# RWKV chunk products: one key matmul against kappa and rho held side by side, paired PSUM banks, and a moved slab boundary

A Trainium2 kernel in raw Bass, reviewed for correctness before it was run.

## The reference

~~~python
import numpy as np
import jax
import jax.numpy as jnp
from jax import lax
D_MODEL = 2048
BATCH = 1
SEQ = 256
DEPTH = 2
CHUNK = 64
RET_WIDTH = D_MODEL // 2
RET_HEADS = 4
RET_HEAD_DIM = RET_WIDTH // RET_HEADS
ROPE_BASE = 10000.0
RET_GN_EPS = 1e-5
RWKV_WIDTH = D_MODEL - RET_WIDTH
RWKV_HEAD_DIM = 64
RWKV_HEADS = RWKV_WIDTH // RWKV_HEAD_DIM
RWKV_LN_EPS = 64e-5
def _rwkv_lora_rank(mult, power):
    return max(32, int(round(mult * RWKV_WIDTH ** power / 32)) * 32)
DECAY_RANK = _rwkv_lora_rank(1.8, 0.5)
ICLR_RANK = _rwkv_lora_rank(1.8, 0.5)
VRES_RANK = _rwkv_lora_rank(1.3, 0.5)
GATE_RANK = _rwkv_lora_rank(0.6, 0.8)
RET_IN = 4 * RET_WIDTH
RWKV_IN = 3 * RWKV_WIDTH + DECAY_RANK + ICLR_RANK + GATE_RANK
EVEN_IN = RET_IN + RWKV_IN
LRU_WIDTH = D_MODEL
LRU_BLOCK = 256
LRU_BLOCKS = LRU_WIDTH // LRU_BLOCK
CONV_WIDTH = 4
LRU_C = 8.0
D_FF = 4 * D_MODEL
NORM_EPS = 1e-6
N_EVEN = (DEPTH + 1) // 2
N_ODD = DEPTH // 2
kernel_name = 'hybrid_retention_rwkv7_rglru_trunk'
def _rmsnorm(x, g):
    x32 = x.astype(jnp.float32)
    y = x32 * lax.rsqrt(jnp.mean(x32 * x32, axis=-1, keepdims=True) + NORM_EPS)
    return (y * g.astype(jnp.float32)).astype(x.dtype)
def _head_norm(y, eps):
    mu = jnp.mean(y, axis=-1, keepdims=True)
    var = jnp.mean(jnp.square(y - mu), axis=-1, keepdims=True)
    return (y - mu) * lax.rsqrt(var + eps)
def _split(z, sizes):
    return jnp.split(z, np.cumsum(sizes)[:-1].tolist(), axis=-1)
def _time_shift(z):
    return jnp.pad(z, ((0, 0), (1, 0), (0, 0)))[:, :-1]
def _rotary(t):
    T, d = t.shape[1], t.shape[-1]
    inv = 1.0 / (ROPE_BASE ** (jnp.arange(0, d, 2, dtype=jnp.float32) / d))
    ang = jnp.arange(T, dtype=jnp.float32)[:, None] * inv[None, :]
    cos = jnp.cos(ang)[None, :, None, :]
    sin = jnp.sin(ang)[None, :, None, :]
    t1, t2 = jnp.split(t, 2, axis=-1)
    return jnp.concatenate([t1 * cos - t2 * sin, t2 * cos + t1 * sin], axis=-1)
def _to_chunks(t):
    B, T, H, d = t.shape
    return t.reshape(B, T // CHUNK, CHUNK, H, d).transpose(1, 0, 3, 2, 4)
def _from_chunks(t):
    Nc, B, H, C, d = t.shape
    return t.transpose(1, 0, 3, 2, 4).reshape(B, Nc * C, H, d)
def _retention(q, k, v):
    B, _, H, dk = q.shape
    dv = v.shape[-1]
    log_g = jnp.log1p(-jnp.exp2(-5.0 - jnp.arange(H, dtype=jnp.float32)))
    pos = jnp.arange(CHUNK, dtype=jnp.float32)
    intra_decay = jnp.exp(log_g[:, None, None] * jnp.abs(pos[:, None] - pos[None, :]))
    q_decay = jnp.exp(log_g[:, None] * (pos + 1.0))[:, :, None]
    k_decay = jnp.exp(log_g[:, None] * (CHUNK - 1.0 - pos))[:, :, None]
    chunk_decay = jnp.exp(log_g * CHUNK)[:, None, None]
    def step(state, qkv):
        qc, kc, vc = qkv
        scores = jnp.einsum('bhnd,bhmd->bhnm', qc, kc) * intra_decay
        out = (jnp.einsum('bhnm,bhme->bhne', scores, vc)
               + jnp.einsum('bhnd,bhde->bhne', qc * q_decay, state))
        state = state * chunk_decay + jnp.einsum('bhmd,bhme->bhde', kc * k_decay, vc)
        return state, out
    s0 = jnp.zeros((B, H, dk, dv), jnp.float32)
    _, out = lax.scan(step, s0, (_to_chunks(q), _to_chunks(k), _to_chunks(v)))
    return _from_chunks(out)
def _rwkv7_scan(r, w, k, v, kk, a):
    B, T, H, N = r.shape
    def step(S, inp):
        r_t, w_t, k_t, v_t, kk_t, a_t = inp
        sa = jnp.einsum('bhvk,bhk->bhv', S, kk_t)
        S = (S * w_t[:, :, None, :]
             - jnp.einsum('bhv,bhk->bhvk', sa, kk_t * a_t)
             + jnp.einsum('bhv,bhk->bhvk', v_t, k_t))
        return S, jnp.einsum('bhvk,bhk->bhv', S, r_t)
    tm = lambda t: jnp.moveaxis(t, 1, 0)
    s0 = jnp.zeros((B, H, N, N), jnp.float32)
    _, y = lax.scan(step, s0, (tm(r), tm(w), tm(k), tm(v), tm(kk), tm(a)))
    return jnp.moveaxis(y, 0, 1)
def _even_mixer(h, w_in, w_out, mu, w0, w2, a0, a2, g2, k_k, k_a, r_k, lnx_w, lnx_b,
                v_first, v_res):
    B, T, _ = h.shape
    heads = lambda t, n: t.reshape(B, T, n, -1)
    z = (h @ w_in).astype(jnp.float32)
    z_ret, z_rw = z[..., :RET_IN], z[..., RET_IN:]
    q, k, v, g = _split(z_ret, [RET_WIDTH] * 4)
    q = _rotary(heads(q, RET_HEADS))
    k = _rotary(heads(k, RET_HEADS)) * (RET_HEAD_DIM ** -0.5)
    y_ret = _head_norm(_retention(q, k, heads(v, RET_HEADS)), RET_GN_EPS)
    out_ret = jax.nn.silu(g) * y_ret.reshape(B, T, RET_WIDTH)
    zs = z_rw + mu * (_time_shift(z_rw) - z_rw)
    r, kr, vr, wl, al, gl = _split(zs, [RWKV_WIDTH] * 3 + [DECAY_RANK, ICLR_RANK, GATE_RANK])
    decay = jnp.exp(-jnp.exp(-jax.nn.softplus(-(w0 + jnp.tanh(wl) @ w2)) - 0.5))
    iclr = jax.nn.sigmoid(a0 + al @ a2)
    gate = jax.nn.sigmoid(gl) @ g2
    if v_res is None:
        v_first = vr
    else:
        v0, v1, v2 = v_res
        vr = vr + (v_first - vr) * jax.nn.sigmoid(v0 + (vr @ v1) @ v2)
    kk = heads(kr * k_k, RWKV_HEADS)
    kk = kk / jnp.maximum(jnp.linalg.norm(kk, axis=-1, keepdims=True), 1e-12)
    kr = kr * (1.0 + (iclr - 1.0) * k_a)
    rh, kh, vh, wh, ah = [heads(t, RWKV_HEADS) for t in (r, kr, vr, decay, iclr)]
    y_rw = _rwkv7_scan(rh, wh, kh, vh, kk, ah)
    y_rw = _head_norm(y_rw, RWKV_LN_EPS).reshape(B, T, RWKV_WIDTH) * lnx_w + lnx_b
    bonus = (jnp.sum(rh * kh * r_k, axis=-1, keepdims=True) * vh).reshape(B, T, RWKV_WIDTH)
    out_rw = (y_rw + bonus) * gate
    mixed = jnp.concatenate([out_ret, out_rw], axis=-1).astype(h.dtype) @ w_out
    return mixed, v_first
def _linear_combine(left, right):
    a_l, b_l = left
    a_r, b_r = right
    return a_l * a_r, a_r * b_l + b_r
def _odd_mixer(h, w_in, conv_w, conv_b, gx_w, gx_b, ga_w, ga_b, lam, w_out):
    B, T, _ = h.shape
    z = (h @ w_in).astype(jnp.float32)
    y_br, x_br = jnp.split(z, 2, axis=-1)
    y_br = jax.nn.gelu(y_br, approximate=True)
    x_br = lax.conv_general_dilated(
        x_br, conv_w.astype(jnp.float32)[:, None, :], window_strides=(1,),
        padding=[(CONV_WIDTH - 1, 0)], dimension_numbers=('NWC', 'WIO', 'NWC'),
        feature_group_count=LRU_WIDTH) + conv_b
    xb = x_br.reshape(B, T, LRU_BLOCKS, LRU_BLOCK)
    gate_x = jax.nn.sigmoid(jnp.einsum('btni,nij->btnj', xb, gx_w).reshape(B, T, LRU_WIDTH) + gx_b)
    gate_a = jax.nn.sigmoid(jnp.einsum('btni,nij->btnj', xb, ga_w).reshape(B, T, LRU_WIDTH) + ga_b)
    log_a = -LRU_C * gate_a * jax.nn.softplus(-lam)
    a = jnp.exp(log_a)
    b = x_br * gate_x * jnp.sqrt(-jnp.expm1(2.0 * log_a))
    _, hs = lax.associative_scan(_linear_combine, (a, b), axis=1)
    return (y_br * hs).astype(h.dtype) @ w_out
def _sq_relu_mlp(h, w1, w2):
    return jnp.square(jax.nn.relu(h @ w1)) @ w2
def setup_inputs(seed: int = 0) -> dict:
    key = jax.random.key(seed)
    ks = iter(jax.random.split(key, 48))
    f32 = jnp.float32
    def normal(shape, scale):
        return jax.random.normal(next(ks), shape, f32) * scale
    def uniform(shape, lo, hi):
        return jax.random.uniform(next(ks), shape, f32, lo, hi)
    def gain(shape):
        return 1.0 + normal(shape, 0.02)
    NE1 = N_EVEN - 1
    ramp = jnp.linspace(0.0, 1.0, RWKV_WIDTH, dtype=f32)
    s = uniform((N_ODD, LRU_WIDTH), 0.9, 0.999) ** (1.0 / LRU_C)
    return {
        'x': normal((BATCH, SEQ, D_MODEL), 1.0),
        'ev_norm': gain((N_EVEN, D_MODEL)),
        'ev_w_in': normal((N_EVEN, D_MODEL, EVEN_IN), D_MODEL ** -0.5),
        'ev_w_out': normal((N_EVEN, RET_WIDTH + RWKV_WIDTH, D_MODEL), (RET_WIDTH + RWKV_WIDTH) ** -0.5),
        'rw_mu': uniform((N_EVEN, RWKV_IN), 0.2, 0.8),
        'rw_w0': -6.5 + 5.0 * ramp ** 0.85 + normal((N_EVEN, RWKV_WIDTH), 0.1),
        'rw_w2': normal((N_EVEN, DECAY_RANK, RWKV_WIDTH), 0.5 * DECAY_RANK ** -0.5),
        'rw_a0': normal((N_EVEN, RWKV_WIDTH), 0.1),
        'rw_a2': normal((N_EVEN, ICLR_RANK, RWKV_WIDTH), 0.5 * ICLR_RANK ** -0.5),
        'rw_g2': normal((N_EVEN, GATE_RANK, RWKV_WIDTH), GATE_RANK ** -0.5),
        'rw_k_k': 0.85 + normal((N_EVEN, RWKV_WIDTH), 0.02),
        'rw_k_a': 1.0 + normal((N_EVEN, RWKV_WIDTH), 0.02),
        'rw_r_k': -0.04 + normal((N_EVEN, RWKV_HEADS, RWKV_HEAD_DIM), 0.1),
        'rw_lnx_w': gain((N_EVEN, RWKV_WIDTH)),
        'rw_lnx_b': normal((N_EVEN, RWKV_WIDTH), 0.02),
        'rw_v0': 1.0 + normal((NE1, RWKV_WIDTH), 0.1),
        'rw_v1': normal((NE1, RWKV_WIDTH, VRES_RANK), RWKV_WIDTH ** -0.5),
        'rw_v2': normal((NE1, VRES_RANK, RWKV_WIDTH), 0.5 * VRES_RANK ** -0.5),
        'od_norm': gain((N_ODD, D_MODEL)),
        'od_w_in': normal((N_ODD, D_MODEL, 2 * LRU_WIDTH), D_MODEL ** -0.5),
        'od_conv_w': normal((N_ODD, CONV_WIDTH, LRU_WIDTH), CONV_WIDTH ** -0.5),
        'od_conv_b': normal((N_ODD, LRU_WIDTH), 0.02),
        'od_gx_w': normal((N_ODD, LRU_BLOCKS, LRU_BLOCK, LRU_BLOCK), LRU_BLOCK ** -0.5),
        'od_gx_b': normal((N_ODD, LRU_WIDTH), 0.02),
        'od_ga_w': normal((N_ODD, LRU_BLOCKS, LRU_BLOCK, LRU_BLOCK), LRU_BLOCK ** -0.5),
        'od_ga_b': normal((N_ODD, LRU_WIDTH), 0.02),
        'od_lam': jnp.log(s) - jnp.log1p(-s),
        'od_w_out': normal((N_ODD, LRU_WIDTH, D_MODEL), LRU_WIDTH ** -0.5),
        'ff_norm': gain((DEPTH, D_MODEL)),
        'ff_w1': normal((DEPTH, D_MODEL, D_FF), D_MODEL ** -0.5),
        'ff_w2': normal((DEPTH, D_FF, D_MODEL), D_FF ** -0.5),
        'final_norm': gain((D_MODEL,)),
    }
def reference(x, ev_norm, ev_w_in, ev_w_out, rw_mu, rw_w0, rw_w2, rw_a0, rw_a2, rw_g2,
              rw_k_k, rw_k_a, rw_r_k, rw_lnx_w, rw_lnx_b, rw_v0, rw_v1, rw_v2,
              od_norm, od_w_in, od_conv_w, od_conv_b, od_gx_w, od_gx_b, od_ga_w, od_ga_b,
              od_lam, od_w_out, ff_norm, ff_w1, ff_w2, final_norm):
    h = x
    v_first = None
    for layer in range(DEPTH):
        if layer % 2 == 0:
            e = layer // 2
            v_res = None if e == 0 else (rw_v0[e - 1], rw_v1[e - 1], rw_v2[e - 1])
            mix, v_first = _even_mixer(
                _rmsnorm(h, ev_norm[e]), ev_w_in[e], ev_w_out[e], rw_mu[e], rw_w0[e], rw_w2[e],
                rw_a0[e], rw_a2[e], rw_g2[e], rw_k_k[e], rw_k_a[e], rw_r_k[e],
                rw_lnx_w[e], rw_lnx_b[e], v_first, v_res)
        else:
            o = layer // 2
            mix = _odd_mixer(
                _rmsnorm(h, od_norm[o]), od_w_in[o], od_conv_w[o], od_conv_b[o],
                od_gx_w[o], od_gx_b[o], od_ga_w[o], od_ga_b[o], od_lam[o], od_w_out[o])
        h = h + mix
        h = h + _sq_relu_mlp(_rmsnorm(h, ff_norm[layer]), ff_w1[layer], ff_w2[layer])
    return _rmsnorm(h, final_norm)
_drawn_inputs = setup_inputs
def setup_inputs(seed=0):
    import zlib
    import numpy as np
    out = dict(_drawn_inputs(seed))
    spreads = {}
    factors = {'rw_w2': 4.131,
     'rw_a0': 3.375,
     'rw_k_k': 94.583,
     'rw_k_a': 6.277,
     'rw_lnx_w': 7.459,
     'rw_lnx_b': 5.472,
     'od_norm': 12.846,
     'od_gx_b': 25.037,
     'od_ga_b': 27.104,
     'final_norm': 23.826,
     'od_conv_b': 3.489,
     'ff_norm': 4.307}
    for name, (base, spread) in spreads.items():
        noise = np.random.default_rng([zlib.crc32(name.encode()), seed]).standard_normal(out[name].shape)
        drawn = base * np.exp(spread * noise) if base else spread * noise
        out[name] = jnp.asarray(drawn.astype(out[name].dtype))
    for name, factor in factors.items():
        out[name] = (out[name] * factor).astype(out[name].dtype)
    return out
~~~

## The kernel before

This version passed the check below.

Parts that the change does not touch are left out, as marked.

~~~python
from contextlib import ExitStack
import concourse.bass as bass
from concourse import mybir
ALU = mybir.AluOpType
ACT = mybir.ActivationFunctionType
AX_X = mybir.AxisListType.X
F32 = mybir.dt.float32
F32R = mybir.dt.float32r
P = 128
T = 256
HALVES = T // P
D = 2048
KT = D // P
WIDE = 512
UNITS = 8
KU = KT // UNITS
RING = 4
CHUNK = 64
NCHUNK = T // CHUNK
RET_W = 1024
RET_HEADS = 4
RW_BLOCKS = 8
LEVELS = 6
CONV = 4
SLAB = 212832
LORA_W = 288
FF = 8192
QUARTERS = FF // D
NORM_EPS = 1e-6
RET_EPS = 1e-5
RW_EPS = 64e-5
DECAY_C = 0.6065306597126334
LRU_C = 8.0
LRU_BLOCKS = 8
COLS = {}
# ... lines 36 to 39 left out
NPAR = sum(n for _, n in COLS.values())
CIDENT, CONES, CLEVEL, CSTRICT, CINCL, CSEG = 0, 128, 256, 256 + 128 * LEVELS, 384 + 128 * LEVELS, 448 + 128 * LEVELS
NCONST = CSEG + 256
def trunk(nc, x_in, params, consts, cossin, rdecay, ev_w_in, ev_w_out, rw_w2, rw_a2, rw_g2, od_w_in, gx_w, ga_w,
          od_w_out, ff_w1, ff_w2, final_norm, out):
    ctx = ExitStack()
    with ctx:
        def sb(name, shape, dt=F32, scope=ctx):
            return scope.enter_context(nc.sbuf_tensor(name, shape, dt))
        sems = {}
        def sem(name):
            if name not in sems:
                sems[name] = ctx.enter_context(nc.semaphore(name))
# ... lines 53 to 58 left out
        slab_start = -(-nc.sbuf_base // 32) * 32
        slab = sb("slab", [P, SLAB // 4])
        class Region:
            def __init__(self, at):
                self.at = at
            def __call__(self, name, shape, dt=F32):
                t = nc.alloc_sbuf_tensor_at(name, shape, dt, offset=slab_start + self.at)
                self.at += nbytes(shape)
                assert self.at <= SLAB, (name, self.at)
                return t
        lasting = Region(0)
        x = lasting("x", [P, HALVES, D])
        xT_hi = lasting("xT_hi", [P, KT, T], F32R)
        xT_lo = lasting("xT_lo", [P, KT, T], F32R)
        raw = lasting("raw", [P, RING, KU, WIDE])
        w_hi = lasting("w_hi", [P, RING, KU, WIDE], F32R)
        w_lo = lasting("w_lo", [P, RING, KU, WIDE], F32R)
        HALF = KT // 2 * T * 4
        low, shared_end = lasting.at, lasting.at + 93568
        lasting = Region(shared_end)
        par = lasting("par", [P, NPAR])
        con = lasting("con", [P, NCONST])
        ssq = lasting("ssq", [P, 4, HALVES])
        rstd = lasting("rstd", [P, HALVES])
        lam = lasting("lam", [P, 6, KT])
        stg = lasting("stg", [P, 2, HALVES, WIDE])
        junk = lasting("junk", [P, WIDE])
        ident = con[:, CIDENT:CIDENT + P]
        at_a = Region(low)
        hidA_hi, hidA_lo = (at_a(n, [P, KT // 2, T], F32R) for n in ("hidA_hi", "hidA_lo"))
        at_b = Region(low + 4 * HALF)
        hidB_hi, hidB_lo = (at_b(n, [P, KT // 2, T], F32R) for n in ("hidB_hi", "hidB_lo"))
        early = Region(low)
        ret_tok = early("ret_tok", [P, 8, HALVES, WIDE])
        z = early("z", [P, 3 * RW_BLOCKS, T])
        rw = Region(early.at)
        lora_in = rw("lora_in", [P, 4, T])
        lora_w = rw("lora_w", [P, 3, P])
        half_bias = rw("half_bias", [P, 2, RW_BLOCKS])
        rw_matrices = rw.at
        def diagonal(name):
            return rw(name, [P, NCHUNK, P])
        v_bd, beta_bd, key_bd, kappa_bd = (diagonal(n) for n in ("v_bd", "beta_bd", "key_bd", "kappa_bd"))
        v_tok, key_tok, beta_tok = (diagonal(n) for n in ("v_tok", "key_tok", "beta_tok"))
        level_a, inv_t, seen_v = (diagonal(n) for n in ("level_a", "inv_t", "seen_v"))
        seen_y = rw("seen_y", [P, 2, NCHUNK, CHUNK])
        state = rw("state", [P, 2, P])
        scaled, rhs_u, u_bd = (rw(n, [P, P]) for n in ("scaled", "rhs_u", "u_bd"))
        decay = rw("decay", [P, NCHUNK, CHUNK + 1])
        decay_end = rw("decay_end", [P, NCHUNK])
        extra = rw("extra", [P, 4, T])
        rt = Region(rw_matrices)
        qT, kT = rt("qT", [P, 8, T]), rt("kT", [P, 8, T])
        table_d = rt("table_d", [P, RET_HEADS, HALVES, T])
        scores = rt("scores", [P, 2, HALVES, T])
        rstat, rmean, rdev = (rw("rstat", [P, HALVES, 6]), rw("rmean", [P, RET_HEADS, HALVES, 2]),
                              rw("rdev", [P, RET_HEADS, HALVES]))
        od_a = Region(low)
        gate_a = od_a("gate_a", [P, KT, T])
        od_b = Region(low + 4 * HALF)
        gate_x = od_b("gate_x", [P, KT, T])
        x_rest = Region(low + 2 * HALF)
        conv = x_rest("conv", [P, KT, T])
        x_raw = od_b("x_raw", [P, KT, T + CONV - 1])
        gate_w = od_b("gate_w", [P, 2, 2, 2, T])
        gate_t = od_b("gate_t", [P, KT, T])
        acc = [ctx.enter_context(nc.psum_tensor(f"acc{i}", [P, WIDE], F32)) for i in range(4)]
        tp = [ctx.enter_context(nc.psum_tensor(f"tp{i}", [P, WIDE], F32)) for i in range(4)]
        def pcol(name, k):
            return par[:, COLS[name][0] + k:COLS[name][0] + k + 1]
        def xT(kt):
            return xT_hi[:, kt, :], xT_lo[:, kt, :]
        def hid(kt):
            a, b = (hidA_hi, hidA_lo) if kt < KT // 2 else (hidB_hi, hidB_lo)
            return a[:, kt % (KT // 2), :], b[:, kt % (KT // 2), :]
        raw_landed = [sem(f"raw_landed{i}") for i in range(RING)]
        hi_ready, lo_ready, unit_used = sem("hi_ready"), sem("lo_ready"), sem("unit_used")
        t_done = [sem("t_done0"), sem("t_done1")]
        x_landed = [sem(f"x_landed{k}") for k in range(4)]
        x_updated, ssq_done = sem("x_updated"), sem("ssq_done")
        stg_written, squared, t_hi, lhs_ready, z_ready = (sem("stg_written"), sem("squared"), sem("t_hi"),
                                                         sem("lhs_ready"), sem("z_ready"))
        var_ready, std_ready, rstd_ready = sem("var_ready"), sem("std_ready"), sem("rstd_ready")
        def wait_count(eng, s, value):
            if not isinstance(value, int) or value > 0:
                eng.wait_ge(s, value)
# ... lines 145 to 156 left out
        def multiply_part(pe, n, part, lhs, bank, wide=WIDE):
# ... lines 158 to 160 left out
            hi, lo = lhs(kt)
            o, tok = acc[2 * bank + h][:, 0:wide], slice(h * P, (h + 1) * P)
            wh, wl = w_hi[:, j % RING, kt % KU, 0:wide], w_lo[:, j % RING, kt % KU, 0:wide]
            nc.tensor.matmul(o, hi[:, tok], wh, start=(kt == 0), stop=False)
            nc.tensor.matmul(o, hi[:, tok], wl, start=False, stop=False)
            last = nc.tensor.matmul(o, lo[:, tok], wh, start=False, stop=(kt == KT - 1))
            if part % 4 == 3:
                last.then_inc(unit_used, 1)
# ... lines 169 to 210 left out
        def act_evacuate(act, g):
            if g["post"] in ("square", "z"):
# ... lines 213 to 215 left out
                for h in range(HALVES):
                    last = act.activation(stg[:, g["bank"], h, 0:g["wide"]], acc[2 * g["bank"] + h][:, 0:g["wide"]],
                                          g.get("func", ACT.Relu if g["post"] == "square" else ACT.Copy),
                                          scale=rstd[:, h:h + 1])
# ... lines 220 to 290 left out
        def dve_after_transpose(dve, g):
# ... lines 292 to 309 left out
            if g["post"] == "z":
                for c in range(-(-g["wide"] // (2 * P))):
                    dve.wait_ge(t_done[b], g["tused"] + 1)
                    g["move"](dve, c, tp[2 * b + c]).then_inc(z_ready, 1)
        def dve_finish_norm(dve, g, late=False):
            if g["post"] == "x" and g["col"] == 3 * WIDE and g.get("summed", True) and (late or not g.get("loaded")):
                dve.wait_ge(std_ready, g["norm"])
# ... lines 317 to 349 left out
        def mlp_group(c, q, g, gain):
# ... lines 351 to 360 left out
            r = residual(at, k, gain, last=last)
            r["free"] = (stg_written, 2 * (c["stg"] + 4 * q + g - 1)) if k < 2 else (x_updated, at["xu"] + k - 1)
            r["need"] = (lhs0 + 6, lhs0 + 8)
            return r
# ... lines 365 to 387 left out
        out_t, cen_t, csq_t, sq_t, kk_t, b_t, km_t, nrm_t = (tile(stg, i) for i in range(8))
        rho_t, em_t = junk[:, 0:T], junk[:, T:2 * T]
        thw_t, sum_t, iclr_t, bon_t = (extra[:, i, :] for i in range(4))
        def lora_move(dve, c, bank):
# ... lines 392 to 394 left out
        LORA = dict(n=0, bank=0, post="z", wide=LORA_W, free=None, need=(12, 16), tused=2, stg=0, norm=1,
# ... lines 396 to 403 left out
        RET_IN = 4 * RET_W
        RET_N, RET_STG = 7, 7
# ... lines 406 to 416 left out
        HEADS = ((slice(0, 64), slice(0, 64)), (slice(64, 128), slice(64, 128)))
        R_BLOCK, K_BLOCK, V_BLOCK = 0, RW_BLOCKS, 2 * RW_BLOCKS
        def chunks(t):
            return t.rearrange("p (c t) -> p c t", c=NCHUNK)
        def in_chunks(t):
            return t.rearrange("p (c n) -> p c n", c=NCHUNK)
        def over_chunks(col, wide=P):
            return con[:, col:col + wide].rearrange("p (o n) -> p o n", o=1).broadcast_to((P, NCHUNK, wide))
        def pcol_at(name, p):
            return par[:, bass.ds(p + COLS[name][0], 1)]
        def z_at(p, block):
            return z[:, bass.ds(p + block, 1), :].rearrange("p o t -> p (o t)")
        def mix_difference(dve, own, dst, src, rows=P):
            dve.tensor_tensor(dst[0:rows, 1:T], src[0:rows, 0:T - 1], src[0:rows, 1:T], ALU.subtract).then_inc(own, 1)
            dve.tensor_scalar(dst[0:rows, 0:1], src[0:rows, 0:1], -1.0, None, ALU.mult).then_inc(own, 1)
        def rwkv_zero(dve):
            for t in (v_bd, beta_bd, key_bd, kappa_bd):
                dve.memset(t[:, :, :], 0.0).then_inc(sem("rw_zeroed"), 1)
            for t in (lora_in[64:128, 0, :], lora_in[0:64, 1, :], lora_in[32:64, 3, :], lora_in[64:128, 3, :],
                      lora_w[32:64, 2, :], lora_w[64:128, 2, :]):
                dve.memset(t, 0.0).then_inc(sem("rw_zeroed"), 1)
            dve.memset(decay[:, :, 0:1], 1.0).then_inc(sem("rw_zeroed"), 1)
        def load_front_lora(pool, p):
            cols = bass.ds(p * P, P)
# ... lines 441 to 446 left out
        def rwkv_prepare_dve(dve):
# ... lines 448 to 452 left out
            rows = (P, P, 32)
            for i, (dst, n) in enumerate(zip((rho_t, em_t, bon_t), rows)):
                mix_difference(dve, sem("lora_difference"), dst, z_lora[:, i, :], n)
            for i, (dst, dif, n) in enumerate(zip((out_t, cen_t, csq_t), (rho_t, em_t, bon_t), rows)):
                once(dve, "lora_difference", 2 * i + 2)
                mu = par[0:n, COLS["mu"][0] + 24 + i:COLS["mu"][0] + 25 + i]
# ... lines 459 to 469 left out
        def dve_front_mix(dve, q):
# ... lines 471 to 473 left out
            dif = sem("difference")
            for t, block in ((kk_t, K_BLOCK), (b_t, R_BLOCK), (km_t, V_BLOCK)):
                mix_difference(dve, dif, t, z_at(q, block))
            for i, (t, block) in enumerate(((kk_t, K_BLOCK), (b_t, R_BLOCK), (km_t, V_BLOCK))):
                dve.wait_ge(dif, 6 * q + 2 * i + 2)
                dve.scalar_tensor_tensor(z_at(q, block), t, pcol_at("mu", q + block), z_at(q, block), ALU.mult, ALU.add)\
                   .then_inc(sem("mixed"), 1)
        def dve_front_decay(dve, own, q):
# ... lines 482 to 487 left out
        def dve_front_key(dve, own, q):
            dve.wait_ge(sem("mixed"), 3 * q + 3)
            own(dve.tensor_scalar(km_t, iclr_t, -1.0, pcol_at("k_a", q), ALU.add, ALU.mult))
            own(dve.scalar_tensor_tensor(km_t, km_t, 1.0, z_at(q, K_BLOCK), ALU.add, ALU.mult))
        def dve_front_sum(dve, q, bank=acc[0]):
            dve.wait_ge(sem("kk_sum_done"), q + 1)
            dve.tensor_scalar(nrm_t, bank[:, 0:T], 1e-24, None, ALU.max).then_inc(sem("kk_sum_read"), 1)
        def dve_front_kk(dve, own, q):
            dve.wait_ge(sem("kk_root_ready"), q + 1)
            own(dve.reciprocal(nrm_t, nrm_t))
            own(dve.scalar_tensor_tensor(kk_t, z_at(q, K_BLOCK), pcol_at("k_k", q), nrm_t, ALU.mult, ALU.mult))
            own(dve.tensor_tensor(b_t, kk_t, iclr_t, ALU.mult))
            own.end()
        def dve_front_keys(dve, q):
            dve.wait_ge(sem("decay_ready"), 2 * q + 2)
            for a, b in HEADS:
                dve.tensor_tensor(beta_bd[a, :, b], chunks(b_t[a]), chunks(em_t[a]), ALU.mult).then_inc(sem("kappa_ready"), 1)
            for a, b in HEADS:
                dve.tensor_tensor(key_bd[a, :, b], chunks(km_t[a]), chunks(em_t[a]), ALU.mult).then_inc(sem("kappa_ready"), 1)
            dve.scalar_tensor_tensor(sq_t, z_at(q, R_BLOCK), pcol_at("r_k", q), km_t, ALU.mult, ALU.mult)\
               .then_inc(sem("bonus_in"), 1)
        def dve_front_kappa(dve, q):
            for a, b in HEADS:
                dve.tensor_tensor(kappa_bd[a, :, b], chunks(kk_t[a]), decay[a, :, 0:CHUNK], ALU.mult).then_inc(sem("kappa_ready"), 1)
        def dve_front_rho(dve, q):
            dve.tensor_tensor(chunks(rho_t), chunks(z_at(q, R_BLOCK)), decay[:, :, 1:CHUNK + 1], ALU.mult)\
               .then_inc(sem("kappa_ready"), 1)
        def act_front_square(act, q):
            act.wait_ge(sem("mixed"), 3 * q + 3)
            act.activation(b_t, z_at(q, K_BLOCK), ACT.Square, scale=pcol_at("k_k", q)).then_inc(sem("kk_square"), 1)
        def act_front_tanh(act, q, bank=acc[1]):
            act.wait_ge(sem("lora_done"), q + 1)
            act.activation(thw_t, bank[:, 0:T], ACT.Tanh, scale=0.5,
                           bias=half_bias[:, 0, bass.ds(q, 1)]).then_inc(sem("tanh_ready"), 1)
            act.activation(iclr_t, bank[:, T:2 * T], ACT.Tanh, scale=0.5,
                           bias=half_bias[:, 1, bass.ds(q, 1)]).then_inc(sem("tanh_ready"), 1)
        def act_front_exp(act, q):
            act.wait_ge(sem("log_decay_ready"), q + 1)
            act.activation(decay[:, :, 1:CHUNK + 1], chunks(sum_t), ACT.Exp, scale=-DECAY_C / 2).then_inc(sem("decay_ready"), 1)
            act.activation(em_t, sum_t, ACT.Exp, scale=DECAY_C / 2).then_inc(sem("decay_ready"), 1)
        def act_front_root(act, q):
            act.wait_ge(sem("kk_sum_read"), q + 1)
            act.activation(nrm_t, nrm_t, ACT.Sqrt).then_inc(sem("kk_root_ready"), 1)
        def act_front_v(act, q):
            for a, b in HEADS:
                act.activation(v_bd[a, :, b], chunks(z_at(q, V_BLOCK)[a]), ACT.Copy).then_inc(sem("v_ready"), 1)
        def mm(out, lhsT, rhs, first=True, last=True):
            return nc.tensor.matmul(out, lhsT, rhs, start=first, stop=last)
        ones = con[:, CONES:CONES + P]
        def pe_front_lora(pe, q, bank=acc[1]):
            pe.wait_ge(sem("front_lora_landed"), 32 * (q + 1))
            if not isinstance(q, int) or q:
                pe.wait_ge(sem("tanh_ready"), 2 * q)
            mm(bank[:, 0:T], lora_w[:, 0, :], lora_in[:, 0, :])
            mm(bank[:, T:2 * T], lora_w[:, 0, :], lora_in[:, 1, :]).then_inc(sem("lora_done"), 1)
        def pe_front_sum(pe, q, bank=acc[0]):
            if not isinstance(q, int) or q > 1:
                pe.wait_ge(sem("gated"), q - 1)
            pe.wait_ge(sem("kk_square"), q + 1)
            mm(bank[:, 0:T], ones, b_t).then_inc(sem("kk_sum_done"), 1)
        def pe_mean(pe, n, bank=acc[0]):
            pe.wait_ge(sem("bonus_ready"), n + 1)
            pe.wait_ge(sem("out_copied"), n + 1)
            mm(bank[:, 0:T], ones, out_t).then_inc(sem("mean_done"), 1)
        def pe_variance(pe, n, bank=acc[0]):
            pe.wait_ge(sem("gate_lora_landed"), 32 * (n + 1))
            pe.wait_ge(sem("centred_square"), n + 1)
            mm(bank[:, 0:T], ones, csq_t)
            mm(bank[:, T:2 * T], lora_w[:, 1, :], lora_in[:, 2, :], last=False)
            mm(bank[:, T:2 * T], lora_w[:, 2, :], lora_in[:, 3, :], first=False).then_inc(sem("variance_done"), 1)
        def dve_centre(dve, n, bank=acc[0]):
            dve.wait_ge(sem("mean_done"), n + 1)
            dve.scalar_tensor_tensor(cen_t, bank[:, 0:T], -1.0 / CHUNK, out_t, ALU.mult, ALU.add).then_inc(sem("centred"), 1)
        def act_centre_square(act, n):
            act.wait_ge(sem("centred"), n + 1)
            act.activation(csq_t, cen_t, ACT.Square).then_inc(sem("centred_square"), 1)
        def dve_variance(dve, n, bank=acc[0]):
            dve.wait_ge(sem("variance_done"), n + 1)
            dve.tensor_scalar(csq_t, bank[:, 0:T], 1.0 / CHUNK, RW_EPS, ALU.mult, ALU.add).then_inc(sem("variance_ready"), 1)
        def act_deviation(act, n):
            act.wait_ge(sem("variance_ready"), n + 1)
# ... lines 569 to 575 left out
        def dve_add_bonus(dve, own, n):
            dve.wait_ge(sem("bonus_ready"), n + 1)
            own(dve.tensor_tensor(cen_t, cen_t, bon_t, ALU.add))
        def dve_gate(dve, own, n, bank=acc[0]):
            dve.tensor_tensor(cen_t, cen_t, bank[:, T:2 * T], ALU.mult).then_inc(sem("gated"), 1)
            own.end()
# ... lines 582 to 590 left out
        def rwkv_pool(pool, p, gate, front, turns=None):
            for l in range(1, LEVELS):
                if l == 1:
                    pool.wait_ge(sem("inv_start"), p + 1)
                else:
                    pool.wait_ge(sem("y_done"), 5 * p + l - 1)
                pool.tensor_tensor(level_a[:, :, :], v_bd[:, :, :], over_chunks(CLEVEL + l * P), ALU.mult)\
                    .then_inc(sem("level_ready"), 1)
                if turns is not None and l < 5:
                    for i in range(3 * (l - 1), 3 * l):
                        rotate_step(pool, turns + i // 6, i % 6)
            if gate:
                pool.wait_ge(sem("variance_done"), p)
                load_gate_lora(pool, p)
            if front:
                pool.wait_ge(sem("lora_done"), p + 2)
                load_front_lora(pool, p + 2)
        def rwkv_dve(dve, p, norm, front):
            g, q = RET_N + p, p + 1
            own = Own(dve, "dve_own", p, 4)
            front_own = Own(dve, "front_own", q, 7)
            norm_own = Own(dve, "norm_own", p - 1, 4)
            if norm:
                dve_centre(dve, p - 1)
                dve.wait_ge(sem("state_ready"), 3 * p)
            own(dve.tensor_copy(decay_end[:, :], decay[:, :, CHUNK]))
            if front:
                dve_front_mix(dve, q)
            dve.wait_ge(sem("products_done"), p + 1)
            dve.tensor_tensor(seen_v[:, :, :], in_chunks(tp[2][:, :]), over_chunks(CSTRICT), ALU.mult)\
               .then_inc(sem("seen_ready"), 1)
            dve.scalar_tensor_tensor(seen_y[:, 0, :, :], chunks(tp[3][:, 0:T]), -1.0, over_chunks(CINCL, CHUNK),
                                     ALU.mult, ALU.mult).then_inc(sem("seen_ready"), 1)
            dve.tensor_tensor(seen_y[:, 1, :, :], chunks(tp[3][:, T:2 * T]), over_chunks(CINCL, CHUNK),
                              ALU.mult).then_inc(sem("seen_ready"), 1)
            dve.wait_ge(sem("a_copied"), p + 1)
            own(dve.tensor_tensor(level_a[:, :, :], v_bd[:, :, :], over_chunks(CLEVEL), ALU.mult))
            dve.wait_ge(sem("tokens_done"), 3 * p + 2)
            dve.tensor_tensor(key_bd[:, :, :], over_chunks(CIDENT), level_a[:, :, :], ALU.subtract).then_inc(sem("inv_start"), 1)
            if norm:
                dve_variance(dve, p - 1)
            split_lo(dve, g, 2)
            split_lo(dve, g, 3)
            for l in range(1, LEVELS):
                dve.wait_ge(sem("y_done"), 5 * p + l)
                if l == 1:
                    dve.wait_ge(sem("tokens_done"), 3 * p + 3)
                dve.tensor_tensor(beta_bd[:, :, :], over_chunks(CIDENT), in_chunks(tp[2][:, :]), ALU.subtract)\
                   .then_inc(sem("w_ready"), 1)
                if l == 1 and norm:
                    dve_inverse_deviation(dve, norm_own, p - 1)
                if l == 2:
                    split_lo(dve, g, 4)
# ... lines 644 to 655 left out
                if l < LEVELS - 1:
                    dve.wait_ge(sem("inv_done"), 4 * p + l)
                    dve.tensor_copy(key_bd[:, :, :], in_chunks(tp[0][:, :])).then_inc(sem("inv_ready"), 1)
            if front:
                dve_front_sum(dve, q)
            split_lo(dve, g, 6)
            if norm:
                dve_result_lo(dve, p - 1)
            for c in range(NCHUNK - 1):
                if c == 0:
                    dve.wait_ge(sem("bonus_done"), p + 1)
                    dve.tensor_tensor(bon_t, acc[0][:, 0:T], z_at(p, V_BLOCK), ALU.mult).then_inc(sem("bonus_ready"), 1)
                dve.wait_ge(sem("state_done"), 3 * p + c + 1)
                new, end = state[:, (c + 1) % 2, :], decay_end[:, c:c + 1]
                if c == 0:
                    dve.tensor_scalar(new, tp[0][:, 0:P], end, None, ALU.mult).then_inc(sem("state_ready"), 1)
                else:
                    dve.scalar_tensor_tensor(new, tp[0][:, 0:P], end, scaled[:, :], ALU.mult, ALU.add)\
                       .then_inc(sem("state_ready"), 1)
                if c < NCHUNK - 2:
                    dve.wait_ge(sem("state_ready"), 3 * p + c + 1)
                    own(dve.tensor_scalar(scaled[:, :], new, decay_end[:, c + 1:c + 2], None, ALU.mult))
# ... lines 678 to 681 left out
            if front:
                dve.wait_ge(sem("inv_t_done"), LEVELS * (p + 1))
                dve_front_keys(dve, q)
                split_lo(dve, g + 1, 0)
                dve.wait_ge(sem("rhs_done"), NCHUNK * (p + 1))
                dve_front_kappa(dve, q)
                dve.wait_ge(sem("out_done"), p + 1)
# ... lines 689 to 693 left out
        def rwkv_act(act, p, norm, front):
            g, q = RET_N + p, p + 1
            act.wait_ge(sem("tokens_done"), 3 * p + 1)
            act.activation(v_tok[:, :, :], in_chunks(tp[0][:, :]), ACT.Copy).then_inc(sem("tokens_ready"), 1)
            if norm:
                act_centre_square(act, p - 1)
            split_hi(act, g, 2)
            split_hi(act, g, 3)
            act.wait_ge(sem("products_done"), p + 1)
            act.activation(v_bd[:, :, :], in_chunks(tp[1][:, :]), ACT.Copy).then_inc(sem("a_copied"), 1)
            act.wait_ge(sem("tokens_done"), 3 * p + 2)
            act.activation(key_tok[:, :, :], in_chunks(tp[0][:, :]), ACT.Copy).then_inc(sem("tokens_ready"), 1)
            if front:
                act_front_square(act, q)
            act.wait_ge(sem("tokens_done"), 3 * p + 3)
            act.activation(beta_tok[:, :, :], in_chunks(tp[3][:, :]), ACT.Copy, scale=-1.0).then_inc(sem("tokens_ready"), 1)
            for l in range(LEVELS):
                act.wait_ge(sem("inv_t_done"), LEVELS * p + l + 1)
                act.activation(inv_t[:, :, :], in_chunks(tp[1][:, :]), ACT.Copy).then_inc(sem("inv_t_ready"), 1)
                if l == 0:
                    if norm:
# ... lines 715 to 725 left out
                if l == 4:
                    if front:
                        act_front_exp(act, q)
            for c in range(NCHUNK):
                act.wait_ge(sem("rhs_done"), NCHUNK * p + c + 1)
                act.activation(rhs_u[:, :], tp[2][:, 0:P], ACT.Copy).then_inc(sem("rhs_ready"), 1)
                act.wait_ge(sem("u_done"), NCHUNK * p + c + 1)
                act.activation(u_bd[:, :], tp[3][:, 0:P], ACT.Copy).then_inc(sem("u_ready"), 1)
                if c == 0:
# ... lines 735 to 745 left out
            for h in range(HALVES):
                act.activation(ret_tok[:, bass.ds(p, 1), h, :].rearrange("p o n -> p (o n)"), acc[2 + h][:, :], ACT.Copy,
                               scale=rstd[:, h:h + 1]).then_inc(stg_written, 1)
            split_hi(act, g + 1, 1)
        def more(pe, p, parts, m):
            due = min(32, parts[0] + m)
            for part in range(parts[1], due):
                multiply_part(pe, RET_N + p, part, xT, 1)
            parts[:] = due, max(due, parts[1])
        def rwkv_pe(pe, p, norm, front, parts):
            pe.wait_ge(sem("v_ready"), 2 * p + 2)
            for c in range(NCHUNK):
                last = nc.tensor.transpose(tp[0][:, c * P:(c + 1) * P], v_bd[:, c, :], ident)
            last.then_inc(sem("tokens_done"), 1)
            if norm:
                pe_mean(pe, p - 1)
            pe.wait_ge(sem("kappa_ready"), 7 * p + 7)
            for c in range(NCHUNK):
                rho = chunks(rho_t)[:, c, :]
                mm(tp[1][:, c * P:(c + 1) * P], kappa_bd[:, c, :], beta_bd[:, c, :])
                mm(tp[2][:, c * P:(c + 1) * P], key_bd[:, c, :], kappa_bd[:, c, :])
                mm(tp[3][:, c * CHUNK:(c + 1) * CHUNK], beta_bd[:, c, :], rho)
                last = mm(tp[3][:, T + c * CHUNK:T + (c + 1) * CHUNK], key_bd[:, c, :], rho)
            last.then_inc(sem("products_done"), 1)
            pe.wait_ge(stg_written, 2 * (RET_STG + p))
            more(pe, p, parts, 3)
            pe.wait_ge(sem("tokens_ready"), 3 * p + 1)
            for c in range(NCHUNK):
                last = nc.tensor.transpose(tp[0][:, c * P:(c + 1) * P], key_bd[:, c, :], ident)
            last.then_inc(sem("tokens_done"), 1)
            if norm:
                pe_variance(pe, p - 1)
            more(pe, p, parts, 2)
            pe.wait_ge(sem("seen_ready"), 3 * p + 3)
            for c in range(NCHUNK):
                last = nc.tensor.transpose(tp[3][:, c * P:(c + 1) * P], beta_bd[:, c, :], ident)
            last.then_inc(sem("tokens_done"), 1)
            more(pe, p, parts, 2)
            pe.wait_ge(sem("inv_start"), p + 1)
            for c in range(NCHUNK):
                last = nc.tensor.transpose(tp[1][:, c * P:(c + 1) * P], key_bd[:, c, :], ident)
            last.then_inc(sem("inv_t_done"), 1)
            if front:
                pe_front_lora(pe, p + 1)
            pe.wait_ge(sem("tokens_ready"), 3 * p + 2)
            for l in range(1, LEVELS):
                more(pe, p, parts, 1)
                pe.wait_ge(sem("level_ready"), 5 * p + l)
                pe.wait_ge(sem("inv_t_ready"), LEVELS * p + l)
                for c in range(NCHUNK):
                    last = mm(tp[2][:, c * P:(c + 1) * P], level_a[:, c, :], inv_t[:, c, :])
                last.then_inc(sem("y_done"), 1)
                more(pe, p, parts, 2)
                pe.wait_ge(sem("w_ready"), 5 * p + l)
                if l > 1:
                    pe.wait_ge(sem("inv_ready"), 4 * p + l - 1)
                for c in range(NCHUNK):
                    last = mm(tp[1][:, c * P:(c + 1) * P], key_bd[:, c, :], beta_bd[:, c, :])
                last.then_inc(sem("inv_t_done"), 1)
                if l < LEVELS - 1:
                    for c in range(NCHUNK):
                        last = mm(tp[0][:, c * P:(c + 1) * P], beta_bd[:, c, :], key_bd[:, c, :])
                    last.then_inc(sem("inv_done"), 1)
                if l == 3 and front:
                    pe_front_sum(pe, p + 1)
            pe.wait_ge(sem("tokens_ready"), 3 * p + 3)
            for c in range(NCHUNK):
                s, v = state[:, c % 2, :], v_tok[:, c, :]
                if c:
                    pe.wait_ge(sem("state_ready"), 3 * p + c)
                    mm(tp[2][:, 0:P], kappa_bd[:, c, :], s, last=False)
                mm(tp[2][:, 0:P], seen_v[:, c, :], v, first=(c == 0)).then_inc(sem("rhs_done"), 1)
                if c == 0:
                    if front:
                        pe.wait_ge(sem("kk_sum_read"), p + 2)
                    else:
                        pe.wait_ge(sem("gated"), p)
                    mm(acc[0][:, 0:T], ones, sq_t).then_inc(sem("bonus_done"), 1)
                more(pe, p, parts, 1)
                if c == 0:
                    pe.wait_ge(sem("inv_t_ready"), LEVELS * (p + 1))
                pe.wait_ge(sem("rhs_ready"), NCHUNK * p + c + 1)
                mm(tp[3][:, 0:P], inv_t[:, c, :], rhs_u[:, :]).then_inc(sem("u_done"), 1)
                more(pe, p, parts, 1)
                pe.wait_ge(sem("u_ready"), NCHUNK * p + c + 1)
                if c < NCHUNK - 1:
                    mm(tp[0][:, 0:P], key_tok[:, c, :], v, last=False)
                    mm(tp[0][:, 0:P], beta_tok[:, c, :], u_bd[:, :], first=False).then_inc(sem("state_done"), 1)
                y = tp[1][:, c * CHUNK:(c + 1) * CHUNK]
                if c:
                    mm(y, s, chunks(rho_t)[:, c, :], last=False)
                mm(y, v, seen_y[:, 1, c, :], first=(c == 0), last=False)
                last = mm(y, u_bd[:, :], seen_y[:, 0, c, :], first=False)
            last.then_inc(sem("out_done"), 1)
            more(pe, p, parts, 32)
        def first_front(role, eng, j):
            if role == "dve":
                if j == 0:
                    once(eng, "masks_landed", 16)
                    rwkv_prepare_dve(eng)
                if j == 5:
                    once(eng, "z_ready", 12)
                    dve_front_mix(eng, 0)
                if j == 7:
                    split_lo(eng, RET_N, 0)
                    own = Own(eng, "front_own", 0, 7)
                    dve_front_sum(eng, 0, acc[2])
                    dve_front_decay(eng, own, 0)
                    dve_front_key(eng, own, 0)
                    dve_front_kk(eng, own, 0)
            elif role == "act":
# ... lines 857 to 861 left out
                if j == 7:
                    split_hi(eng, RET_N, 0)
                    act_front_tanh(eng, 0, acc[3])
                    act_front_exp(eng, 0)
                    act_front_root(eng, 0)
            elif role == "pe":
                if j == 6:
                    once(eng, "masks_landed", 16)
                    once(eng, "lora_inputs", 4)
                    eng.wait_ge(stg_written, 12)
                    pe_front_sum(eng, 0, acc[2])
                    pe_front_lora(eng, 0, acc[3])
        def even_in(role, eng, prev, parts):
            def first_norm(role, eng, j):
# ... lines 876 to 903 left out
        def rwkv(role, eng, parts):
            LAST = RW_BLOCKS - 1
# ... lines 906 to 909 left out
            elif role == "pool":
# ... lines 911 to 915 left out
                load_front_lora(eng, 1)
                rwkv_pool(eng, 0, False, True)
                with eng.Fori(1, 4) as p:
                    rwkv_pool(eng, p, True, True)
# ... lines 920 to 922 left out
            elif role == "dve":
# ... lines 924 to 926 left out
                dve_front_rho(eng, 0)
                rwkv_dve(eng, 0, False, True)
                with eng.Fori(1, LAST) as p:
                    rwkv_dve(eng, p, True, True)
                rwkv_dve(eng, LAST, True, False)
            elif role == "act":
                rwkv_act(eng, 0, False, True)
                with eng.Fori(1, LAST) as p:
                    rwkv_act(eng, p, True, True)
                rwkv_act(eng, LAST, True, False)
            elif role == "pe":
                parts[0] = 0
                once(eng, "z_ready", 14)
                rwkv_pe(eng, 0, False, True, parts)
                with eng.Fori(1, LAST) as p:
                    rwkv_pe(eng, p, True, True, [0, 0])
                rwkv_pe(eng, LAST, True, False, [0, 0])
        def ret_view(kind, h, half=None, part=None):
            group, c0 = 2 * kind + h // 2, (h % 2) * 2 * P + (part or 0) * P
# ... lines 946 to 969 left out
        RET_DONE = 2 * (RET_STG + 8)
        LAST = RW_BLOCKS - 1
        QK_BANKS = ((2, 3), (0, 1), (2, 3), (0, 1))
        OUT_BANKS = (tp[2], tp[3], tp[0], tp[1])
        SCORE_BANKS = (acc[3], acc[2], acc[3], acc[2])
        Y_BANKS = (acc[2], acc[3], tp[2], tp[3])
# ... lines 976 to 1144 left out
        C_EVEN_OUT = dict(n=15, tused=(6, 5), xu=0, xs=4, thi=16, lhs=16, norm=1)
# ... lines 1146 to 1168 left out
        C_ODD = after_mlp(C_MLP0, "od_norm")
        ODD_STG, ODD_Z = C_ODD["stg"], 14
# ... lines 1171 to 1343 left out
        C_ODD_OUT = dict(C_ODD, n=C_ODD["n"] + 8, tused=[t + 4 for t in C_ODD["tused"]])
# ... lines 1345 to 1347 left out
        C_END = after_mlp(C_MLP1, None)
# ... lines 1349 to 1457 left out
def kernel(**inputs):
# ... lines 1459 to 1479 left out
    args = {k: nc.dram_tensor(f"in_{k}", v.shape, mybir.dt.from_np(v.dtype), kind="ExternalInput").ap()
            for k, v in arrays.items()}
    out = nc.dram_tensor("out", (T, D), F32, kind="ExternalOutput").ap()
# ... lines 1483 to 1486 left out
~~~

## The change

The per-chunk products key·kappa and key·rho share a stationary operand, so the change stores kappa and rho next to each other in one `seen` buffer and computes both with a single 192-column matmul. Two 192-column results fit in a PSUM bank, so the four chunks fill parts of `tp[2]` and `tp[3]`, now allocated as one two-bank tensor. The beta·rho product moves to `acc[1]`, which is free at that point of the trip. The Vector engine masks the results with five instructions instead of three, and the shared region grows by the 1024 bytes that `seen` adds.

~~~diff
--- before.py
+++ after.py
@@ -73,9 +73,9 @@
         raw = lasting("raw", [P, RING, KU, WIDE])
         w_hi = lasting("w_hi", [P, RING, KU, WIDE], F32R)
         w_lo = lasting("w_lo", [P, RING, KU, WIDE], F32R)
         HALF = KT // 2 * T * 4
-        low, shared_end = lasting.at, lasting.at + 93568
+        low, shared_end = lasting.at, lasting.at + 94592
         lasting = Region(shared_end)
         par = lasting("par", [P, NPAR])
         con = lasting("con", [P, NCONST])
         ssq = lasting("ssq", [P, 4, HALVES])
@@ -97,9 +97,11 @@
         half_bias = rw("half_bias", [P, 2, RW_BLOCKS])
         rw_matrices = rw.at
         def diagonal(name):
             return rw(name, [P, NCHUNK, P])
-        v_bd, beta_bd, key_bd, kappa_bd = (diagonal(n) for n in ("v_bd", "beta_bd", "key_bd", "kappa_bd"))
+        v_bd, beta_bd, key_bd = (diagonal(n) for n in ("v_bd", "beta_bd", "key_bd"))
+        seen = rw("seen", [P, NCHUNK, P + CHUNK])
+        kappa_bd, rho_in = seen[:, :, 0:P], seen[:, :, P:P + CHUNK]
         v_tok, key_tok, beta_tok = (diagonal(n) for n in ("v_tok", "key_tok", "beta_tok"))
         level_a, inv_t, seen_v = (diagonal(n) for n in ("level_a", "inv_t", "seen_v"))
         seen_y = rw("seen_y", [P, 2, NCHUNK, CHUNK])
         state = rw("state", [P, 2, P])
@@ -122,9 +124,11 @@
         x_raw = od_b("x_raw", [P, KT, T + CONV - 1])
         gate_w = od_b("gate_w", [P, 2, 2, 2, T])
         gate_t = od_b("gate_t", [P, KT, T])
         acc = [ctx.enter_context(nc.psum_tensor(f"acc{i}", [P, WIDE], F32)) for i in range(4)]
-        tp = [ctx.enter_context(nc.psum_tensor(f"tp{i}", [P, WIDE], F32)) for i in range(4)]
+        tp_pair = [ctx.enter_context(nc.psum_tensor(f"tp_pair{i}", [P, 2, WIDE], F32)) for i in range(2)]
+        tp = [tp_pair[i // 2][:, i % 2, :] for i in range(4)]
+        tp_seen = tp_pair[1][:, :, 0:2 * (P + CHUNK)].rearrange("p b (c n) -> p b c n", c=2)
         def pcol(name, k):
             return par[:, COLS[name][0] + k:COLS[name][0] + k + 1]
         def xT(kt):
             return xT_hi[:, kt, :], xT_lo[:, kt, :]
@@ -509,9 +513,9 @@
         def dve_front_kappa(dve, q):
             for a, b in HEADS:
                 dve.tensor_tensor(kappa_bd[a, :, b], chunks(kk_t[a]), decay[a, :, 0:CHUNK], ALU.mult).then_inc(sem("kappa_ready"), 1)
         def dve_front_rho(dve, q):
-            dve.tensor_tensor(chunks(rho_t), chunks(z_at(q, R_BLOCK)), decay[:, :, 1:CHUNK + 1], ALU.mult)\
+            dve.tensor_tensor(rho_in, chunks(z_at(q, R_BLOCK)), decay[:, :, 1:CHUNK + 1], ALU.mult)\
                .then_inc(sem("kappa_ready"), 1)
         def act_front_square(act, q):
             act.wait_ge(sem("mixed"), 3 * q + 3)
             act.activation(b_t, z_at(q, K_BLOCK), ACT.Square, scale=pcol_at("k_k", q)).then_inc(sem("kk_square"), 1)
@@ -616,14 +620,16 @@
             own(dve.tensor_copy(decay_end[:, :], decay[:, :, CHUNK]))
             if front:
                 dve_front_mix(dve, q)
             dve.wait_ge(sem("products_done"), p + 1)
-            dve.tensor_tensor(seen_v[:, :, :], in_chunks(tp[2][:, :]), over_chunks(CSTRICT), ALU.mult)\
-               .then_inc(sem("seen_ready"), 1)
-            dve.scalar_tensor_tensor(seen_y[:, 0, :, :], chunks(tp[3][:, 0:T]), -1.0, over_chunks(CINCL, CHUNK),
+            for b in range(2):
+                two = slice(2 * b, 2 * b + 2)
+                dve.tensor_tensor(seen_v[:, two, :], tp_seen[:, b, :, 0:P], over_chunks(CSTRICT)[:, two, :], ALU.mult)\
+                   .then_inc(sem("seen_ready"), 1)
+                dve.tensor_tensor(seen_y[:, 1, two, :], tp_seen[:, b, :, P:P + CHUNK], over_chunks(CINCL, CHUNK)[:, two, :],
+                                  ALU.mult).then_inc(sem("seen_ready"), 1)
+            dve.scalar_tensor_tensor(seen_y[:, 0, :, :], chunks(acc[1][:, 0:T]), -1.0, over_chunks(CINCL, CHUNK),
                                      ALU.mult, ALU.mult).then_inc(sem("seen_ready"), 1)
-            dve.tensor_tensor(seen_y[:, 1, :, :], chunks(tp[3][:, T:2 * T]), over_chunks(CINCL, CHUNK),
-                              ALU.mult).then_inc(sem("seen_ready"), 1)
             dve.wait_ge(sem("a_copied"), p + 1)
             own(dve.tensor_tensor(level_a[:, :, :], v_bd[:, :, :], over_chunks(CLEVEL), ALU.mult))
             dve.wait_ge(sem("tokens_done"), 3 * p + 2)
             dve.tensor_tensor(key_bd[:, :, :], over_chunks(CIDENT), level_a[:, :, :], ALU.subtract).then_inc(sem("inv_start"), 1)
@@ -760,13 +766,11 @@
             if norm:
                 pe_mean(pe, p - 1)
             pe.wait_ge(sem("kappa_ready"), 7 * p + 7)
             for c in range(NCHUNK):
-                rho = chunks(rho_t)[:, c, :]
                 mm(tp[1][:, c * P:(c + 1) * P], kappa_bd[:, c, :], beta_bd[:, c, :])
-                mm(tp[2][:, c * P:(c + 1) * P], key_bd[:, c, :], kappa_bd[:, c, :])
-                mm(tp[3][:, c * CHUNK:(c + 1) * CHUNK], beta_bd[:, c, :], rho)
-                last = mm(tp[3][:, T + c * CHUNK:T + (c + 1) * CHUNK], key_bd[:, c, :], rho)
+                mm(acc[1][:, c * CHUNK:(c + 1) * CHUNK], beta_bd[:, c, :], rho_in[:, c, :])
+                last = mm(tp_seen[:, c // 2, c % 2, :], key_bd[:, c, :], seen[:, c, :])
             last.then_inc(sem("products_done"), 1)
             pe.wait_ge(stg_written, 2 * (RET_STG + p))
             more(pe, p, parts, 3)
             pe.wait_ge(sem("tokens_ready"), 3 * p + 1)
@@ -775,9 +779,9 @@
             last.then_inc(sem("tokens_done"), 1)
             if norm:
                 pe_variance(pe, p - 1)
             more(pe, p, parts, 2)
-            pe.wait_ge(sem("seen_ready"), 3 * p + 3)
+            pe.wait_ge(sem("seen_ready"), 5 * p + 5)
             for c in range(NCHUNK):
                 last = nc.tensor.transpose(tp[3][:, c * P:(c + 1) * P], beta_bd[:, c, :], ident)
             last.then_inc(sem("tokens_done"), 1)
             more(pe, p, parts, 2)
@@ -832,9 +836,9 @@
                     mm(tp[0][:, 0:P], key_tok[:, c, :], v, last=False)
                     mm(tp[0][:, 0:P], beta_tok[:, c, :], u_bd[:, :], first=False).then_inc(sem("state_done"), 1)
                 y = tp[1][:, c * CHUNK:(c + 1) * CHUNK]
                 if c:
-                    mm(y, s, chunks(rho_t)[:, c, :], last=False)
+                    mm(y, s, rho_in[:, c, :], last=False)
                 mm(y, v, seen_y[:, 1, c, :], first=(c == 0), last=False)
                 last = mm(y, u_bd[:, :], seen_y[:, 0, c, :], first=False)
             last.then_inc(sem("out_done"), 1)
             more(pe, p, parts, 32)
~~~

## The check

The check is the build for the chip, then a run in the instruction-level simulator with its race detector on. The run must end, and the outputs must be finite and agree with the reference within bounds. The ways it can end:

A. it passes
B. a data race: two accesses to the same memory (SBUF, PSUM or DRAM) that nothing orders, a PSUM bank conflict among them
C. a semaphore race: a wait that different increments can meet, or an increment or clear that is not ordered with a wait and can change what the wait sees
D. deadlock or hang: instructions wait on each other for ever, whether the build finds the cycle, the simulator stops, or the run times out
E. NaN or inf turns up in an output or on the way
F. wrong values: finite, but they differ from the reference by more than the check allows
G. a read of memory that was never written or still holds another tile's data, or an access out of bounds
H. the build refuses the kernel: no space, an operand or instruction that the hardware rules do not allow, or a check of the builder such as low-precision accumulation
I. the chip stops the program with an error

## The review, before the run

**`acc[1]`, the newly borrowed bank.** In trip p, PE writes `acc[1][:, 0:T]`, DVE reads it for `seen_y[:, 0]`, and `pe_front_lora` then overwrites the bank.
- The overwrite comes after `pe.wait_ge(sem("seen_ready"), 5 * p + 5)` in PE order, so the DVE read is finished.
- In the other direction, the products of trip p+1 overwrite what `act_front_tanh` read. They wait for `kappa_ready` at 7(p+1)+7. Those increments come after DVE consumed `iclr_t` and the decay, both derived from the two tanh outputs.
- At p = 0 the products run before PE's `stg_written` wait for 14. The last projection group in bank 0 is covered by `once(eng, "z_ready", 14)`. Seven groups give 2 increments each, and the last needs ACT's evacuation of `acc[0]` and `acc[1]`. The first front uses `acc[2]` and `acc[3]`.
- `more` writes only `acc[2]` and `acc[3]`; mean, variance and bonus use `acc[0]`.

**`seen_ready`.** Two passes of two increments plus one make 5 per trip, and the only visible wait is 5p+5. The increments of trip p+1 need `products_done`, which PE issues later, so no wait can be met early. The final count is 40.

**PSUM geometry.** Four `acc` banks and two pairs make eight.
- `tp_seen[:, c // 2, c % 2, :]` starts at column 0 or 192 and ends at 384 or earlier, so no matmul crosses a bank.
- Each matmul is its own start/stop group. The second start clears written-bits but not data, as with the earlier four-per-bank layout.
- DVE reads one bank per instruction, with one PSUM input each. ACT reads `tp[1]` meanwhile.
- `tp[3]` is rewritten after the `seen_ready` wait and `tp[2]` later still.

**`seen` in SBUF.** The 192 columns are fully written: `rwkv_zero` and the head blocks cover kappa, and `dve_front_rho` covers rho.
- Kappa is rewritten after `rhs_done` reaches 4(p+1). The rho rewrite appears to follow the `out_done` wait, as before.
- Kappa may be written while PE still reads rho for `y`. The columns interleave but share no bytes, so only a detector that compares bounding ranges would object.

**Masks and mapping.** `two = slice(2 * b, 2 * b + 2)` matches c // 2 and c % 2. Key·rho goes to `seen_y[:, 1]` and negated beta·rho to `seen_y[:, 0]`, as before. Slicing the zero-step mask to two chunks keeps its shape.

**Space.** `seen` is 3072 bytes against 2048, and the boundary moves by exactly 1024. With 64-byte rounding the rw region ends at 94592, the new figure. (`nbytes` rounds to 32, with which it ends a little lower, at 94496.) Low is 98304, so lasting buffers start at 192896. Constants, stg, junk and the small buffers add about 16.6 KB. An estimated 275 parameter columns add about 1.1 KB, giving roughly 210.7 KB (decimal) against 212832. A large hidden `lasting` allocation is the only way to overflow.

**Shifted overlays.** Everything from `v_tok` on moves 1024 bytes under `qT`, `kT`, `table_d` and `scores`.
- `kT` now covers the end of `seen` and half of `level_a`.
- `table_d` covers the other half of `level_a` through `state`.
- `scores` gains `scaled` and `rhs_u` and loses `iclr_t`.
- PE reads the `seen`, `level_a` and `rhs_u` data, and finishes before `out_done`. DVE's `scaled` reads precede the `state_ready` signal PE needs.
- The old `table_d` overlay already had to wait for the final `seen_y` and state reads, so a whole-table load behind that point remains safe. A load split by head with finer waits would not.

**API and numerics.** `tp[i]` becomes an access pattern; visible uses only slice or rearrange it. The products and their contraction are unchanged.

Least trusted: the hidden retention load into `table_d` against the shifted layout, then hidden uses of `rho_t` or `seen_ready`.

A 85%, B 6%, C 1%, D 1%, E 1%, F 2%, G 1%, H 3%, I 0%.

Forecast: A.

## The result

The version passed the check. It also gave the right result on a Trainium2 chip.

## An earlier try

An earlier version of this change failed with a data race:

~~~text
RaceCondition: Single-core race (core 0)
WRITE(extra_88) without proper synchronization with prior op READ(par_55) which is DVE instruction #107, but this WRITE is only synchronized with DVE instructions through #100.
Prior Instruction I-5481 : DVE TensorScalarPtr wait:S[masks_landed]>=16 out=[dt.float32@half_bias_70_set:[[16, 128], [1, 8]]] in=[dt.float32@par_55_set+27:[[275, 128], [1, 8]], 0.5] op0=AluOpType.mult reverse0=False op1=AluOpType.bypass reverse1=False apply_transpose=False is_tensor_scalar_addr=False is_scalar_tensor_tensor=False is_tensor_tensor_scan=False negate_second_output=False  update:S[half_bias_ready]++1
Current Instruction I-5488 : DVE TensorTensor out=[dt.float32@extra_88_set+769:[[1024, 32], [1, 255]]] in=[dt.float32@extra_88_set+512:[[1024, 32], [1, 255]], dt.float32@extra_88_set+513:[[1024, 32], [1, 255]]] op=AluOpType.subtract  update:S[lora_difference]++1
~~~

From that version to this one:

~~~diff
--- before.py
+++ after.py
@@ -68,19 +68,19 @@
                 return t
         lasting = Region(0)
         x = lasting("x", [P, HALVES, D])
         xT_hi = lasting("xT_hi", [P, KT, T], F32R)
         xT_lo = lasting("xT_lo", [P, KT, T], F32R)
         raw = lasting("raw", [P, RING, KU, WIDE])
         w_hi = lasting("w_hi", [P, RING, KU, WIDE], F32R)
         w_lo = lasting("w_lo", [P, RING, KU, WIDE], F32R)
         HALF = KT // 2 * T * 4
-        low, shared_end = lasting.at, lasting.at + 93568
+        low, shared_end = lasting.at, lasting.at + 94592
         lasting = Region(shared_end)
         par = lasting("par", [P, NPAR])
         con = lasting("con", [P, NCONST])
         ssq = lasting("ssq", [P, 4, HALVES])
         rstd = lasting("rstd", [P, HALVES])
         lam = lasting("lam", [P, 6, KT])
         stg = lasting("stg", [P, 2, HALVES, WIDE])
         junk = lasting("junk", [P, WIDE])
         ident = con[:, CIDENT:CIDENT + P]
~~~

## Which parts matter

Each of these was run through the same check:

- the change without its part at lines 620 to 625 (from `dve.tensor_tensor(seen_v[:, :, :], in_chunks(tp[2][:, :]), over_chunks`) of the kernel before: deadlocked ("DeadlockException: Deadlock detected! / simulate(): machine quiescent with 28 timeline(s) still parked — deadlock: /   core 0 I-15501: parked on SemWait { wait: SyncWait { sync_type: semaphore, id: 105, ant_name: Some("lo_ready"), wait_mode: sem_ge_reg, wait_value: None, wait_reg: Some("SP_tmp_316") }, receive_overhead_ns: 0 }")
- the change without its part at lines 779 to 836 (from `pe.wait_ge(sem("seen_ready"), 3 * p + 3)`) of the kernel before: failed with a data race ("PsumBankConflict: PSUM bank conflict (core 0): PE WRITE(tp_pair1) and the earlier DVE READ(tp_pair1) both use PSUM bank 7, partitions 0-31, and nothing orders them: the earlier instruction is DVE instruction #170 and engine PE is only synchronized with DVE instructions through #169. Two engines may not access one 2048-byte PSUM bank within the same 32-partition quadrant at the same time, reads included and whether or not their bytes overlap (here partitions 0-127 on DVE and 0-127 on PE): the bank is one single-ported RAM per partition and the hardware do")

## Why

**The slab boundary.** The earlier try decides this place. It differs from the passing version only in `low, shared_end = lasting.at, lasting.at + 94592`, where it still had 93568.

Counting sizes rounded up to 32 bytes, the old `rw` region ends at 93472, just below 93568. `seen` takes 3072 bytes where `kappa_bd` took 2048, so everything after it moves by 1024. `extra` then covers 90240 to 94336.

With the boundary at 93568, the last slot `bon_t` (93312 to 94336) runs 768 bytes into `par`. Parameter column 27 falls on element 91 of `bon_t`. That matches the report: a write at `extra_88_set+769` against the read of `par_55_set+27` that forms `half_bias`.

The assertion `assert self.at <= SLAB` cannot catch this, because it compares against the end of the slab and not against the next region. Ordering those two instructions would not have been enough either, since the write destroys parameters. That last point is read from the addresses and was not run.

**The `seen_ready` count.** DVE now gives five increments a trip: two passes of two, then one. PE waits with `pe.wait_ge(sem("seen_ready"), 5 * p + 5)`. Both halves were run with the other left out.

- **Wait left at `3 * p + 3`.** On trip 0 three increments let PE pass, with the fourth instruction still to read `tp_seen[:, 1, :, P:P + CHUNK]`. PE then transposes into `tp[3]`. The report shows PE synchronized through DVE #169 and a conflict with #170 on bank 7 of `tp_pair1`. That fits the third and fourth increments of trip 0.
- **DVE part left old.** In PE order the `seen_ready` wait stands before the first `y_done` increment. In DVE order the three `seen_ready` increments stand before the wait for `y_done`, and more come only in the next trip. On trip 0 PE waits for 5 and gets 3, and DVE can get no further than its wait for `y_done`. The one parked wait printed, on `lo_ready`, is not part of that cycle; this cycle is counted from the code.

**`acc[1]`.** The beta·rho product is read by DVE as the last of the five increments, so the same 5p+5 wait stands before `pe_front_lora` overwrites the bank. In the other direction, `kappa_ready` at 7p+7 comes after DVE has used what ACT read from that bank. On trip 0 `once(eng, "z_ready", 14)` comes first. A shorter wait here was not run separately.

**Two results per bank.** `tp_seen` places results at columns 0 and 192, ending at 384, so no matmul leaves its bank. The Trainium skill's PSUM page says that a starting matmul clears the written-bits of the bank and not the data, so the second result leaves the first intact.

**`seen` used again.** Kappa is rewritten after `rhs_done` reaches 4(p+1), while PE may still read `rho_in` for the last `y`. Those columns are disjoint, and the detector accepted it.

**Not settled.** Line 836 was left old only together with the wait, so a stale `rho_t` there was not run alone. The retention tables over the shifted buffers are ordered in lines left out. The pass covers them but does not show which wait does it.

## On a chip

The version also gave the right result on a Trainium2 chip, so correctness there is settled for the run made. Beyond that, the PSUM page of the Trainium skill says a bank collision can return wrong data and end with an error status; here that rests on the waits in the code and the simulator's conflict check, and nothing shown repeats the chip run or varies its timing.

## The review in hindsight

The forecast was right, and two steps decided it. The first was working the layout to a number: "With 64-byte rounding the rw region ends at 94592, the new figure." The earlier try shows that this boundary was the place that failed. The second was counting "5 per trip" against 5p+5; both part runs fail when that pairing is broken.

The estimate of 275 parameter columns is confirmed by the tool text, where the row step of `par_55_set` is 275.

One real gap is in how the space was judged. The review, measuring against 212832, names a large hidden `lasting` allocation as "the only way to overflow". A region running past `shared_end` into `par` is an overflow too, and the assertion does not see it. The review had closed that case by its own sum, but it did not say that the printed assertion does not guard it.

The place named as least trusted, the retention load over the shifted buffers, held.

## What to carry to other kernels

When a buffer inside a hand-placed region grows, add up the whole region and compare it with the start of the next one; an assertion on the outer limit does not see two regions overlap. When one masked read is split into several instructions, recount the increments per trip and change every wait on that semaphore: too small a wait can let the next PSUM write meet the last read, and too large a wait can hang. If the split spans banks, check that the wait covers the last read of each bank.
